# Reworked split of the last sixteen rows: an eight-row first load, and the final eight rows loaded as four contiguous runs with two carried partial rows

A Trainium2 kernel in Tile, reviewed for correctness before it was run.

## The reference

~~~python
import numpy as np
def setup_inputs():
    batch, seq, dim = 32, 512, 1024
    return {
        "x": np.random.randn(batch, seq, dim).astype(np.float32),
    }
def reference(x: np.ndarray) -> np.ndarray:
    return np.sum(x, axis=-1).astype(np.float32)
import numpy as _np_drawn
_drawn = setup_inputs
def setup_inputs():
    _np_drawn.random.seed(184264718)
    return _drawn()
~~~

## The kernel before

This version passed the check below.

~~~python
from contextlib import ExitStack
import concourse.bass as bass
import concourse.tile as tile
from concourse import mybir
from concourse._compat import with_exitstack
def issue_first_load_at_entry(nc):
    main, *rest = nc.main_func.blocks
    SP = mybir.EngineType.SP
    for block in rest:
        insts = list(block.instructions)
        at = next(
            (k for k, i in enumerate(insts) if isinstance(i, mybir.InstDMACopy) and i.engine == SP),
            None,
        )
        if at is None:
            continue
        load = insts.pop(at)
        assert not load.sync_info.on_wait
        block.instructions = insts
        entry = list(main.instructions)
        k = next(k for k, i in enumerate(entry) if isinstance(i, mybir.InstDrain) and i.engine == SP)
        main.instructions = entry[:k] + [load] + entry[k:]
        return
@with_exitstack
def kernel_body(
    ctx: ExitStack,
    tc: tile.TileContext,
    x: bass.AP,
    out: bass.AP,
):
    nc = tc.nc
    nc.at_finalize(issue_first_load_at_entry)
    tc.close()
    tc.compile()
    fp32 = mybir.dt.float32
    P = 128
    batch, seq, dim = x.shape
    rows = batch * seq
    J = rows // P
    BIG = 16
    x_r = x.flatten_outer_dims()
    out_r = out.rearrange("b s -> (b s)")
    ONE = BIG
    TWO = J - ONE
    def region(first, n):
        lo, hi = first * P, (first + n) * P
        return (
            x_r[lo:hi, :].rearrange("(p j) d -> p j d", j=n),
            out_r[lo:hi].rearrange("(p j) -> p j", j=n),
        )
    x_a, out_a = region(0, ONE)
    x_b, out_b = region(ONE, TWO)
    def rows_from(j, n):
        if j < ONE:
            return x_a[:, j : j + n, :]
        return x_b[:, j - ONE : j - ONE + n, :]
    last = J // BIG - 1
    tail = last * BIG
    FIRST = 7
    c, width = 536, 488
    bufs = [
        ctx.enter_context(nc.sbuf_tensor(f"rows_{k}", [P, BIG * dim + 4], fp32))
        for k in range(3)
    ]
    sums = ctx.enter_context(nc.sbuf_tensor("sums", [P, J], fp32))
    unread = [
        ctx.enter_context(nc.psum_tensor(f"unread_{k}", [P, dim], fp32)) for k in range(4)
    ]
    def semaphore(name):
        return ctx.enter_context(nc.semaphore(name=name))
    def block_of(t, a, n):
        return t[:, a * dim : (a + n) * dim].rearrange("p (n d) -> p n d", d=dim)
    def load(dst, src, k):
        sem = semaphore(f"load_{k}")
        if k == "first":
            nc.sync.dma_start(out=dst, in_=src).then_inc(sem, 16)
        else:
            nc.gpsimd.dma_start(out=dst, in_=src, single_packet=True).then_inc(sem, 16)
        return sem
    summed = semaphore("summed")
    def vec(j, block):
        n = block.shape[1]
        return nc.vector.tensor_reduce(
            out=sums[:, j : j + n],
            in_=block,
            axis=mybir.AxisListType.X,
            op=mybir.AluOpType.add,
        )
    def halves(dst, src):
        n = src.shape[-1] // 2
        return nc.vector.tensor_tensor_reduce(
            out=src[:, :n],
            in0=src[:, :n],
            in1=src[:, n:],
            scale=1.0,
            scalar=0.0,
            op0=mybir.AluOpType.add,
            op1=mybir.AluOpType.add,
            accum_out=dst,
        )
    acts = semaphore("acts")
    n_acts = 0
    def act(j, src, landed=None):
        nonlocal n_acts
        if landed is not None:
            nc.scalar.wait_ge(landed, 16)
        if n_acts >= len(unread):
            nc.scalar.wait_ge(acts, n_acts - len(unread) + 1)
        nc.scalar.activation(
            out=unread[n_acts % len(unread)][:, :],
            in_=src,
            func=mybir.ActivationFunctionType.Copy,
            accum_out=sums[:, j : j + 1],
        ).then_inc(acts, 1)
        n_acts += 1
    t = bufs[0]
    block = block_of(t, 0, FIRST)
    landed = load(block, rows_from(tail, FIRST), "first")
    loads = [(landed, tail, block)]
    for g in range(last):
        t = bufs[(1 + g) % 3]
        if g > 1:
            nc.gpsimd.wait_ge(summed, g - 1)
        block = block_of(t, 0, BIG)
        loads.append((load(block, rows_from(g * BIG, BIG), g), g * BIG, block))
    a = BIG - 1
    t = bufs[(1 + last) % 3]
    whole = t[:, a * dim + c : BIG * dim + 2]
    part = t[:, a * dim : a * dim + c]
    nc.vector.memset(whole[:, width + 1 :], 0.0)
    for landed, j, block in loads[:-1]:
        nc.vector.wait_ge(landed, 16)
        vec(j, block).then_inc(summed, 1)
    nc.gpsimd.wait_ge(summed, last - 1)
    six = load(block_of(t, FIRST, 6), rows_from(tail + FIRST, 6), "six")
    two = load(block_of(t, FIRST + 6, 2), rows_from(tail + FIRST + 6, 2), "two")
    j = tail + a
    row = rows_from(j, 1)[:, 0, :]
    left = load(part, row[:, :c], "left")
    right = load(whole[:, 1 : width + 1], row[:, c:], "right")
    paired = semaphore("paired")
    pieces = (loads[-1] + (7,), (six, tail + FIRST, block_of(t, FIRST, 6), 2),
              (two, tail + FIRST + 6, block_of(t, FIRST + 6, 2), 1))
    for k, (landed, first, block, n_act) in enumerate(pieces):
        n = block.shape[1]
        nc.vector.wait_ge(landed, 16)
        for q in range(n - n_act):
            op = halves(sums[:, first + q : first + q + 1], block[:, q, :])
            if q == n - n_act - 1:
                op.then_inc(paired, 1)
        for q in range(n - n_act, n):
            act(first + q, block[:, q, :], landed if q == n - n_act else None)
    early = semaphore("early")
    nc.scalar.wait_ge(acts, 7)
    nc.scalar.wait_ge(paired, 1)
    nc.scalar.wait_ge(two, 16)
    nc.scalar.dma_start(out=out_b[:, : TWO - BIG], in_=sums[:, ONE : J - BIG]).then_inc(early, 16)
    nc.scalar.dma_start(out=out_a, in_=sums[:, :ONE]).then_inc(early, 16)
    nc.scalar.wait_ge(early, 32)
    carried = semaphore("carried")
    nc.vector.wait_ge(left, 16)
    halves(whole[:, :1], part).then_inc(carried, 1)
    nc.vector.wait_ge(right, 16)
    nc.vector.wait_ge(carried, 1)
    halves(sums[:, j : j + 1], whole).then_inc(paired, 1)
    stored = semaphore("stored")
    nc.sync.wait_ge(paired, len(pieces) + 1)
    nc.sync.wait_ge(acts, n_acts)
    nc.sync.dma_start(out=out_b[:, TWO - BIG :], in_=sums[:, J - BIG :]).then_inc(stored, 16)
    nc.sync.wait_ge(stored, 16)
_INS = ['x']
_OUTS = [((32, 512), 'float32')]
def kernel(**inputs):
    import numpy as _np
    import concourse.bacc as _bacc
    import concourse.tile as _tile
    from concourse import mybir as _mybir
    from concourse.bass_utils import run_bass_kernel_spmd as _run
    nc = _bacc.Bacc("TRN2", target_bir_lowering=False, num_devices=1)
    arrays, args = {}, []
    for name in _INS:
        a = _np.ascontiguousarray(inputs[name])
        if a.dtype.kind in "iu":
            a = a.astype(_np.int64)
        arrays[f"in_{name}_dram"] = a
        args.append(nc.dram_tensor(f"in_{name}_dram", a.shape, _mybir.dt.from_np(a.dtype), kind="ExternalInput").ap())
    for i, (shape, dtype) in enumerate(_OUTS):
        dt = _mybir.dt.from_np(_np.dtype(dtype))
        args.append(nc.dram_tensor(f"out_{i}_dram", shape, dt, kind="ExternalOutput").ap())
    with _tile.TileContext(nc) as tc:
        kernel_body(tc, *args)
    r = _run(nc, [arrays], core_ids=[0])
    got = tuple(r.results[0][f"out_{i}_dram"] for i in range(len(_OUTS)))
    return got[0]
~~~

## The change

The kernel sums 16384 rows of 1024 floats, and this version reshapes the tail so that less work remains after the last bytes land. The first load takes eight rows. The final eight come as two long runs and two short ones, so rows 5 and 7 of the group are each cut into a left and a right part. Each left part is summed early into the slot before its right part; a zero word after the right part makes the length even, and one more pairwise add finishes the row. Both zero words are set by a single strided memset at the start, and ScalarE and VectorE share the remaining rows.

~~~diff
--- before.py
+++ after.py
@@ -55,10 +55,9 @@
             return x_a[:, j : j + n, :]
         return x_b[:, j - ONE : j - ONE + n, :]
     last = J // BIG - 1
     tail = last * BIG
-    FIRST = 7
-    c, width = 536, 488
+    FIRST = 8
     bufs = [
         ctx.enter_context(nc.sbuf_tensor(f"rows_{k}", [P, BIG * dim + 4], fp32))
         for k in range(3)
     ]
@@ -122,50 +121,68 @@
         if g > 1:
             nc.gpsimd.wait_ge(summed, g - 1)
         block = block_of(t, 0, BIG)
         loads.append((load(block, rows_from(g * BIG, BIG), g), g * BIG, block))
-    a = BIG - 1
+    j = tail + FIRST
+    SIXTH, EIGHTH = 484, 774
     t = bufs[(1 + last) % 3]
-    whole = t[:, a * dim + c : BIG * dim + 2]
-    part = t[:, a * dim : a * dim + c]
-    nc.vector.memset(whole[:, width + 1 :], 0.0)
-    for landed, j, block in loads[:-1]:
+    def right_part(at, n):
+        return t[:, at : at + n + 2], t[:, at + 1 : at + n + 1]
+    rows5, left6 = block_of(t, 0, 5), t[:, 5 * dim : 5 * dim + SIXTH]
+    c = 7 * dim
+    row7, left8 = t[:, c : c + dim], t[:, c + dim : c + dim + EIGHTH]
+    whole6, right6 = right_part(6 * dim, dim - SIXTH)
+    whole8, right8 = right_part(9 * dim, dim - EIGHTH)
+    zeros = [at * dim + dim - n + 1 for at, n in ((6, SIXTH), (9, EIGHTH))]
+    nc.vector.memset(t[:, zeros[0] : zeros[1] + 1 : zeros[1] - zeros[0]], 0.0)
+    for landed, first, block in loads[:-1]:
         nc.vector.wait_ge(landed, 16)
-        vec(j, block).then_inc(summed, 1)
+        vec(first, block).then_inc(summed, 1)
     nc.gpsimd.wait_ge(summed, last - 1)
-    six = load(block_of(t, FIRST, 6), rows_from(tail + FIRST, 6), "six")
-    two = load(block_of(t, FIRST + 6, 2), rows_from(tail + FIRST + 6, 2), "two")
-    j = tail + a
-    row = rows_from(j, 1)[:, 0, :]
-    left = load(part, row[:, :c], "left")
-    right = load(whole[:, 1 : width + 1], row[:, c:], "right")
+    line = rows_from(j, 8).rearrange("p n d -> p (n d)")
+    runs = ((t[:, : 5 * dim + SIXTH], 0), (t[:, c : c + dim + EIGHTH], 6 * dim),
+            (right6, 5 * dim + SIXTH), (right8, 7 * dim + EIGHTH))
+    five, seventh, sixth, eighth = (
+        load(dst, line[:, at : at + dst.shape[-1]], f"run_{k}")
+        for k, (dst, at) in enumerate(runs)
+    )
+    def sum_of(row):
+        return sums[:, j + row : j + row + 1]
     paired = semaphore("paired")
-    pieces = (loads[-1] + (7,), (six, tail + FIRST, block_of(t, FIRST, 6), 2),
-              (two, tail + FIRST + 6, block_of(t, FIRST + 6, 2), 1))
-    for k, (landed, first, block, n_act) in enumerate(pieces):
-        n = block.shape[1]
-        nc.vector.wait_ge(landed, 16)
-        for q in range(n - n_act):
-            op = halves(sums[:, first + q : first + q + 1], block[:, q, :])
-            if q == n - n_act - 1:
-                op.then_inc(paired, 1)
-        for q in range(n - n_act, n):
-            act(first + q, block[:, q, :], landed if q == n - n_act else None)
+    carried = semaphore("carried")
+    landed, first, block = loads[-1]
+    n_pairs = 10
+    nc.vector.wait_ge(landed, 16)
+    for q in range(n_pairs):
+        op = halves(sums[:, first + q : first + q + 1], block[:, q, :])
+    op.then_inc(paired, 1)
+    for q in range(n_pairs, BIG):
+        act(first + q, block[:, q, :], landed if q == n_pairs else None)
+    n_early = n_acts
+    nc.vector.wait_ge(five, 16)
+    halves(whole6[:, :1], left6).then_inc(carried, 1)
+    for q in range(3):
+        halves(sum_of(q), rows5[:, q, :])
+    for q in range(3, 5):
+        act(j + q, rows5[:, q, :], five if q == 3 else None)
+    act(j + 6, row7, seventh)
     early = semaphore("early")
-    nc.scalar.wait_ge(acts, 7)
+    nc.scalar.wait_ge(acts, n_early)
     nc.scalar.wait_ge(paired, 1)
-    nc.scalar.wait_ge(two, 16)
+    nc.scalar.wait_ge(seventh, 16)
     nc.scalar.dma_start(out=out_b[:, : TWO - BIG], in_=sums[:, ONE : J - BIG]).then_inc(early, 16)
     nc.scalar.dma_start(out=out_a, in_=sums[:, :ONE]).then_inc(early, 16)
     nc.scalar.wait_ge(early, 32)
-    carried = semaphore("carried")
-    nc.vector.wait_ge(left, 16)
-    halves(whole[:, :1], part).then_inc(carried, 1)
-    nc.vector.wait_ge(right, 16)
-    nc.vector.wait_ge(carried, 1)
-    halves(sums[:, j : j + 1], whole).then_inc(paired, 1)
+    done = semaphore("done")
+    nc.vector.wait_ge(seventh, 16)
+    halves(whole8[:, :1], left8).then_inc(carried, 1)
+    nc.vector.wait_ge(sixth, 16)
+    nc.vector.wait_ge(carried, 2)
+    halves(sum_of(5), whole6)
+    nc.vector.wait_ge(eighth, 16)
+    halves(sum_of(7), whole8).then_inc(done, 1)
     stored = semaphore("stored")
-    nc.sync.wait_ge(paired, len(pieces) + 1)
+    nc.sync.wait_ge(done, 1)
     nc.sync.wait_ge(acts, n_acts)
     nc.sync.dma_start(out=out_b[:, TWO - BIG :], in_=sums[:, J - BIG :]).then_inc(stored, 16)
     nc.sync.wait_ge(stored, 16)
 _INS = ['x']
~~~

## The check

The check is the build for the chip, then a run in the instruction-level simulator with its race detector on. The run must end, and the outputs must be finite and agree with the reference within bounds. The ways it can end:

A. it passes
B. a data race: two accesses to the same memory (SBUF, PSUM or DRAM) that nothing orders, a PSUM bank conflict among them
C. a semaphore race: a wait that different increments can meet, or an increment or clear that is not ordered with a wait and can change what the wait sees
D. deadlock or hang: instructions wait on each other for ever, whether the build finds the cycle, the simulator stops, or the run times out
E. NaN or inf turns up in an output or on the way
F. wrong values: finite, but they differ from the reference by more than the check allows
G. a read of memory that was never written or still holds another tile's data, or an access out of bounds
H. the build refuses the kernel: no space, an operand or instruction that the hardware rules do not allow, or a check of the builder such as low-precision accumulation
I. the chip stops the program with an error

## The review, before the run

**Geometry.** `J` = 128, `last` = 7, `tail` = 112, `j` = 120. The tail buffer is `bufs[(1 + last) % 3]` = `bufs[2]`.
- The runs cover `line` as [0, 5604), [6144, 7942), [5604, 6144) and [7942, 8192). That is all 8192 words, once each.
- Destinations are [0, 5604), [7168, 8966), [6145, 6685) and [9217, 9467), which are disjoint.
- `whole6` is [6144, 6686) and `whole8` is [9216, 9468). Lengths 542, 252, 484 and 774 are all even, as `halves` needs.

**Zero words (least trust).** `zeros` is 6·1024+1024−484+1 = 6685 and 9·1024+1024−774+1 = 9467. The strided slice gives exactly these two columns.
- In the old version the zero sat at column 15360+536+489 = 16385. That is in the four-word pad past `BIG * dim` = 16384, and no load touches that column.
- The new columns lie inside the area that `block_of(t, 0, BIG)` covers.
- `bufs[2]` receives the loads g = 1 and g = 4, each writing columns 0 to 16383.

**Memset against load g = 1.** The memset is the first VectorE instruction and waits on nothing. Load g = 1 is issued from GpSimd, and `if g > 1:` skips its wait.
- Neither side waits for a semaphore that the other raises. The first VectorE wait is for the SP load, and it comes after the memset.
- Engines are ordered only by semaphores (the Trainium skill, "Trainium Architecture — The Big Picture"). These are two unordered writes to columns 6685 and 9467 of `bufs[2]`, which a race detector should report early in the run.

**Values without the detector.** Load g = 4 waits for `summed` ≥ 3. VectorE raises that after the memset, so this overwrite is ordered and certain.
- Nothing zeroes the words again. `right6` stops at 6684 and `right8` at 9466.
- `halves(sum_of(5), whole6)` and `halves(sum_of(7), whole8)` would each add one stale element of block g = 4. That makes 256 outputs wrong by about one unit normal. The race should come first.

**Buffer reuse.** Loads g = 2 to 6 wait for `summed` ≥ 1 to 5, each covering the previous user of its buffer. The four tail runs follow `nc.gpsimd.wait_ge(summed, last - 1)`, which is 6. Load g = 4 is the sixth block summed, so this is safe.

**Carries.** `carried` is raised by the `left6` and `left8` sums, both on VectorE. `nc.vector.wait_ge(carried, 2)` comes after both, so there is no deadlock and both carries are covered. Waits on `sixth` and `eighth` precede the reads of the right parts.

**ScalarE.** There are 6 + 2 + 1 = 9 activations. The rotation over four `unread` tensors keeps its wait. Rows 3 and 4 wait on `five` and row 6 on `seventh`. VectorE's in-place writes touch other columns.

**Early store.** It sends `sums` 16 to 111 and 0 to 15. Rows 96 to 105 are covered by `paired` ≥ 1, rows 106 to 111 by `acts` ≥ 6, and the earlier `vec` results by VectorE order before `paired`. Safe.

**Final store.** `done` follows the last VectorE instruction and `acts` must reach 9. Columns 112 to 119 come from the first block, and 120 to 127 are each written once.

**Build and space.** The buffers take 3·65552 + 512 bytes per partition, as before. A memset with a column step is an ordinary access pattern. The hook still finds the first SP DMA, which has no wait.

Chances: A 3%, B 77%, C 2%, D 1%, E 1%, F 13%, G 1%, H 2%, I 0%.

Forecast: B

## The result

The version failed with a data race.

~~~text
RaceCondition: Single-core race (core 0)
WRITE(rows_2) without proper synchronization with prior op WRITE(rows_2) which is DVE instruction #1, but this WRITE is only synchronized with DVE instructions through #0. The current op is SDMA packets on SWDGE queue 0 (qPoolDynamic) engines 0,1,2,3,4,5,6,7,8,9,10,11,12,13,14,15 (#1 on engine 0).
Prior Instruction I-96 : DVE Memset out=[dt.float32@rows_2_set+6685:[[16388, 128], [2782, 2]]] mode=Const constant=0 
Current Instruction I-85 :  PL DMACopy out=[dt.float32@rows_2_set:[[16388, 128], [1, 16384]]] in=[dt.float32@in_x_dram_set+2097152:[[114688, 128], [1, 16384]]] queue=qPoolDynamic mode=Copy oob_is_err=True cce_op=AluOpType.bypass single_packet=True ant_dge_precooked=False  update:S[load_1]+=16
~~~

## The repair

A later version passed the same check. Against the failing version:

~~~diff
--- before.py
+++ after.py
@@ -58,10 +58,14 @@
     tail = last * BIG
     FIRST = 8
     bufs = [
-        ctx.enter_context(nc.sbuf_tensor(f"rows_{k}", [P, BIG * dim + 4], fp32))
+        ctx.enter_context(nc.sbuf_tensor(f"rows_{k}", [P, BIG * dim], fp32))
         for k in range(3)
     ]
     sums = ctx.enter_context(nc.sbuf_tensor("sums", [P, J], fp32))
+    SIXTH, EIGHTH = 484, 774
+    ends = ctx.enter_context(
+        nc.sbuf_tensor("ends", [P, 2 * dim - SIXTH - EIGHTH + 4], fp32)
+    )
     unread = [
         ctx.enter_context(nc.psum_tensor(f"unread_{k}", [P, dim], fp32)) for k in range(4)
     ]
@@ -123,17 +127,14 @@
         block = block_of(t, 0, BIG)
         loads.append((load(block, rows_from(g * BIG, BIG), g), g * BIG, block))
     j = tail + FIRST
-    SIXTH, EIGHTH = 484, 774
     t = bufs[(1 + last) % 3]
-    def right_part(at, n):
-        return t[:, at : at + n + 2], t[:, at + 1 : at + n + 1]
     rows5, left6 = block_of(t, 0, 5), t[:, 5 * dim : 5 * dim + SIXTH]
-    c = 7 * dim
+    c = 6 * dim
     row7, left8 = t[:, c : c + dim], t[:, c + dim : c + dim + EIGHTH]
-    whole6, right6 = right_part(6 * dim, dim - SIXTH)
-    whole8, right8 = right_part(9 * dim, dim - EIGHTH)
-    zeros = [at * dim + dim - n + 1 for at, n in ((6, SIXTH), (9, EIGHTH))]
-    nc.vector.memset(t[:, zeros[0] : zeros[1] + 1 : zeros[1] - zeros[0]], 0.0)
+    six = dim - SIXTH + 2
+    whole6, whole8 = ends[:, :six], ends[:, six:]
+    right6, right8 = whole6[:, 1:-1], whole8[:, 1:-1]
+    nc.vector.memset(ends[:, six - 1 :: whole8.shape[-1]], 0.0)
     for landed, first, block in loads[:-1]:
         nc.vector.wait_ge(landed, 16)
         vec(first, block).then_inc(summed, 1)
~~~

## Which parts matter

Each of these was run through the same check:

- only the part of the repair at lines 61 to 61 (from `ctx.enter_context(nc.sbuf_tensor(f"rows_{k}", [P, BIG * dim + 4], fp32`) of the failing version: failed with a data race, as before
- only the part of the repair at lines 65 to 65 (from `unread = [`) of the failing version: failed with a data race, as before
- the repair without its part at lines 61 to 61 (from `ctx.enter_context(nc.sbuf_tensor(f"rows_{k}", [P, BIG * dim + 4], fp32`) of the failing version: passed the check
- the repair without its part at lines 126 to 136 (from `SIXTH, EIGHTH = 484, 774`) of the failing version: failed with a data race, as before

## Why

**The fault.** This line puts the two zero words inside the area that the streamed blocks use:

`nc.vector.memset(t[:, zeros[0] : zeros[1] + 1 : zeros[1] - zeros[0]], 0.0)`

Here `t` is `bufs[2]`, and `zeros` works out to columns 6685 and 9467. The message shows the same place: `rows_2_set+6685` with a step of 2782, which is 9467 − 6685.

The other write is the load of trip g = 1, into `bufs[(1 + 1) % 3]`, also `bufs[2]`. The message names it through `S[load_1]`, and its source offset 2097152 is 16·128·1024, the start of region b. It writes columns 0 to 16383 of every partition, so it covers both zero words.

Nothing orders the two. The memset is the first instruction on VectorE. On GpSimd, `if g > 1:` skips the wait for trips 0 and 1, so the load is issued without having heard from VectorE. The message says this as `only synchronized with DVE instructions through #0`, while the memset is `DVE instruction #1`.

The earlier version zeroed column 15896 + 489 = 16385. That column lies in the four-word pad that starts at `BIG * dim` = 16384, and no load writes it; the old `right` load ends at column 16384. Moving the cut rows down to columns 6144 and 9216 lost that protection.

**A second fault behind it.** Trip g = 4 also loads into `bufs[2]`, after `summed` reaches 3. VectorE raises `summed` only after the memset, so this overwrite is ordered and always happens. No later line restores the zeros: `right6` ends at column 6684 and `right8` at 9466. `whole6` and `whole8` would therefore each add one stale element of block g = 4. The race stopped the run first, so this was not run. Ordering the memset before load g = 1 would silence the race and leave the stale words in place (not run).

**The repair.** A separate tensor `ends` of 794 columns now holds the right parts. `six` is 542, so `whole6` is [0, 542) and `whole8` is [542, 794). The memset writes columns 541 and 793. The only loads into `ends` are `right6`, [1, 541), and `right8`, [543, 793). No load touches a zero word, so the race and the stale words both go. This is a cure, not a silencing.

**What the runs of parts decide.**
- Shortening `bufs` by the four-word pad has nothing to do with it. Alone it fails as before, and the repair without it passes.
- Allocating `ends` alone fails as before, because the memset still goes to `t`.
- The repair without the part at lines 126 to 136 fails with a data race. That part moves `whole6`, `whole8` and the memset into `ends`, and needs the allocation to exist.

Within that part, `c = 6 * dim` was not tried apart. By the arithmetic, columns 6144 to 7167 are free once `whole6` has left, and the run into [6144, 7942) stays clear of the one ending at 5604. The old `c` would be disjoint too, so the line looks like packing and not cure (not run).

**Not settled.** No run shows the size of the value error against the tolerance, or which of the two early writes would land last.

## On a chip

By the code, yes: load g = 4 always overwrites both zero words before they are used, so two rows in each of 128 partitions, 256 outputs, would carry one stale element each. The reported race could also zero two elements per partition of block g = 1 if the memset landed after that load, since engines are ordered only by semaphores (the Trainium skill, "Trainium Architecture — The Big Picture"). Nothing was run on a chip, and how likely the late memset is there is not shown.

## The review in hindsight

The forecast was right, and for the cause that the message reports. The deciding step was to compute the zero columns, 6685 and 9467, and compare them with the old column 16385 in the pad: "The new columns lie inside the area that `block_of(t, 0, BIG)` covers." It then listed the loads into `bufs[2]` and saw that "`if g > 1:` skips its wait" for g = 1, which is the pair of instructions in the message.

It also separated the unordered write of g = 1 from the ordered overwrite by g = 4, and put the race first. The run bears out that order. The value fault itself was not reached by any run, but the arithmetic holds, and it shows why a semaphore alone would not have repaired the kernel.

## What to carry to other kernels

When a constant is written once at the start into a rotating buffer, list every load that uses that buffer before the constant is read, and check that none covers its columns. A constant that was safe in padding can stop being safe when the layout moves it inside the loaded area. Look especially at the first trips, where a reuse wait is skipped: an early write by another engine may have nothing to order it there. Keeping such constants in a tensor whose loads leave those columns alone removed the race here.
